# A change to a kernel

A Trainium2 kernel in raw Bass. Each change is traced through the code before it is run; then its result is given, and at the end why.

## The inputs

From the reference program:

~~~python
D_MODEL = 1024
BATCH = 1
SEQ = 512
DEPTH = 2
DEC_BATCH = 8
DEC_SEQ = 1
PAST_LEN = 2048
PAGE_SIZE = 128
N_META = 16
N_HEADS = 8
HEAD_DIM = 64
N_KV_HEADS = 4
GROUP = N_HEADS // N_KV_HEADS
ROT_DIM = HEAD_DIM // 4
ROPE_THETA = 500000.0
ATT_W = N_HEADS * HEAD_DIM
KV_W = N_KV_HEADS * HEAD_DIM
N_IDX_HEADS = 8
IDX_DIM = 64
IDX_ROT_DIM = IDX_DIM // 4
IDX_W_SCALE = (N_IDX_HEADS * IDX_DIM) ** -0.5
TOPK_MAX = 256
QBLOCK = 128
N_REC_HEADS = 4
REC_KEY_DIM = 128
REC_VAL_DIM = 128
REC_W = N_REC_HEADS * REC_KEY_DIM
REC_V = N_REC_HEADS * REC_VAL_DIM
REC_CHUNK = 64
D_FF = -(-8 * D_MODEL // (3 * 256)) * 256
EPS = 1e-6
SPLIT_SIZES = (ATT_W, KV_W, KV_W, N_IDX_HEADS * IDX_DIM, IDX_DIM, N_IDX_HEADS,
               REC_W, REC_W, REC_V, REC_V, D_MODEL, D_MODEL)
D_IN = sum(SPLIT_SIZES)
kernel_name = "meta_dsa_hgrn2_gated_hybrid_step"
_drawn_inputs = setup_inputs
def setup_inputs(seed: int = 0) -> dict:
    key = jax.random.key(seed)
    ks = jax.random.split(key, 24)
    f32 = jnp.float32
    n_pages = PAST_LEN // PAGE_SIZE
    n_pool = (DEC_BATCH * n_pages * 5) // 4
    def nrm(k, shape, scale):
        return jax.random.normal(k, shape, f32) * scale
    def gain(k, shape):
        return 1.0 + 0.01 * jax.random.normal(k, shape, f32)
    page_table = jax.random.permutation(ks[7], n_pool)[:DEC_BATCH * n_pages].reshape(DEC_BATCH, n_pages).astype(jnp.int32)
    return {
        "x_prompt": nrm(ks[0], (BATCH, SEQ, D_MODEL), 1.0),
        "x_sample": nrm(ks[1], (DEC_BATCH, DEC_SEQ, D_MODEL), 1.0),
        "cache_k": nrm(ks[2], (DEPTH, n_pool, PAGE_SIZE, N_KV_HEADS, HEAD_DIM), 1.0),
        "cache_v": nrm(ks[3], (DEPTH, n_pool, PAGE_SIZE, N_KV_HEADS, HEAD_DIM), 1.0),
        "cache_idx_k": nrm(ks[4], (DEPTH, n_pool, PAGE_SIZE, IDX_DIM), 1.0),
        "state_rec": nrm(ks[5], (DEPTH, DEC_BATCH, N_REC_HEADS, REC_KEY_DIM, REC_VAL_DIM), 0.5),
        "page_table": page_table,
        "meta_tokens": nrm(ks[6], (N_META, D_MODEL), 1.0),
        "w_in": nrm(ks[8], (DEPTH, D_MODEL, D_IN), D_MODEL ** -0.5),
        "norm_mix": gain(ks[9], (DEPTH, D_MODEL)),
        "q_norm": gain(ks[10], (DEPTH, HEAD_DIM)),
        "k_norm": gain(ks[11], (DEPTH, HEAD_DIM)),
        "lb_raw": nrm(ks[12], (DEPTH, REC_W), 0.1),
        "rec_norm": gain(ks[13], (DEPTH, REC_VAL_DIM)),
        "w_pa": nrm(ks[14], (DEPTH, ATT_W, D_MODEL), ATT_W ** -0.5),
        "w_pb": nrm(ks[15], (DEPTH, REC_V, D_MODEL), REC_V ** -0.5),
        "w_o": nrm(ks[16], (DEPTH, D_MODEL, D_MODEL), D_MODEL ** -0.5),
        "norm_ffn": gain(ks[17], (DEPTH, D_MODEL)),
        "w_gu": nrm(ks[18], (DEPTH, D_MODEL, 2 * D_FF), D_MODEL ** -0.5),
        "w_down": nrm(ks[19], (DEPTH, D_FF, D_MODEL), D_FF ** -0.5),
    }
def setup_inputs(seed=0):
    import zlib
    import numpy as np
    out = dict(_drawn_inputs(seed))
    spreads = {}
    factors = {'norm_mix': 4.014, 'q_norm': 8.0, 'k_norm': 5.218, 'rec_norm': 8.0, 'norm_ffn': 4.936}
    for name, (base, spread) in spreads.items():
        noise = np.random.default_rng([zlib.crc32(name.encode()), seed]).standard_normal(out[name].shape)
        drawn = base * np.exp(spread * noise) if base else spread * noise
        out[name] = __import__('jax').numpy.asarray(drawn.astype(out[name].dtype))
    for name, factor in factors.items():
        out[name] = (out[name] * factor).astype(out[name].dtype)
    return out
~~~

## The kernel

This version passes the check below. Parts that the changes do not touch are left out, as marked.

~~~python
def constants():
    import numpy as np
    P, T, TP = 128, 536, 528
    parts, where, at = [], {}, 0
    def add(name, a):
        nonlocal at
        full = np.zeros((P, a.shape[1]), np.float32)
        full[: a.shape[0]] = a
        where[name] = (at, a.shape[0], a.shape[1])
        parts.append(full)
        at += a.shape[1]
    i = np.arange(P)
# ... lines 13 to 49 left out
        half = 64 >> lev
# ... lines 51 to 54 left out
def build(nc, t, out):
# ... lines 56 to 60 left out
    ds = bass.ds
    P = 128
    DEPTH, DM, DFF = 2, 1024, 2816
    NP, NB = 512, 8
    META = 16
    TP = NP + META
    T = TP + NB
    HT = T // 2
    KT = DM // P
    NPOOL, PAGE, PAGES, PAST = 160, 128, 16, 2048
    TOPK_P, TOPK_S = 128, 256
# ... lines 72 to 77 left out
    SC_AT = [0, 0, 256, 640, 1152]
    COUNT = 1000
    HALVES = [64, 32, 16, 8, 4, 2, 1]
    A_TILES = [12, 8, 9, 10, 11, 4, 5, 6, 7, 0, 1, 2, 3]
    UA, UB, UC, UP, UO = 0, 16, 32, 48, 64
    HID = [12, 10]
    UG = [72, 112]
    UD = [96, 132]
    UNITS = 148
    OA, OB, OC, OP, OO = 0, 14, 30, 46, 62
    OG = [70, 102]
    OD = [94, 122]
    OUTS = 130
# ... lines 91 to 131 left out
    with ctx:
        def sb(name, shape, dt=f32):
            return ctx.enter_context(nc.sbuf_tensor(name, shape, dt))
        def sem(name):
            return ctx.enter_context(nc.semaphore(name))
        x = sb("x", [P, KT, T])
        normed = sb("normed", [P, 2, KT, T], f32r)
        raw = [sb(f"raw{i}", [P, 8, P]) for i in range(4)]
        w_hi = [sb(f"w_hi{i}", [P, 8, P], f32r) for i in range(2)]
# ... lines 141 to 149 stand in the diff
        pages_i = sb("pages_i", [P, 1], i32)
# ... lines 151 to 156 left out
        top8, top8b = top8_pair[:, 0, :], top8_pair[:, 1, :]
# ... lines 158 to 187 left out
        def place(name, shape, offset, dt=f32):
            n = 1
            for d in shape[1:]:
                n *= d
            n *= 1 if dt == u8 else 4
            assert offset + n <= size, (name, offset + n, size)
            return nc.alloc_sbuf_tensor_at(name, shape, dt, offset=base + offset)
        TB = T * 4
        A = place("proj_att", [P, 13, T], 0)
        PB0 = 29248
        B = place("proj_rec", [P, 16, T], PB0)
# ... lines 199 to 201 left out
        o = PB0 + 16 * TB
        tok = place("tok", [P, 5, 584], o); o_tok = o; o += 5 * 584 * 4
        k_dup = place("k_dup", [P, 2, T], o); o += 2 * TB
        sc = place("sc", [P, 1680], o); o_sc = o; o += 1680 * 4
# ... lines 206 to 211 stand in the diff
        code = place("code", [P, 129], o_p)
# ... lines 213 to 215 left out
        lists = place("lists", [P, 137], o_p + 4 * 544)
# ... lines 217 to 223 left out
        sq = place("sq", [P, 2, T], o_v)
        std = place("std", [P, T], o_v + 2 * TB)
        tmp = place("tmp", [P, 2, T], o_v + 3 * TB)
# ... lines 227 to 234 left out
        gate_out = place("gate_out", [P, 2, T], o_v + 3 * TB)
# ... lines 236 to 249 left out
        silu = place("silu", [P, T], 24 * TB)
# ... lines 251 to 254 left out
        acc = [ctx.enter_context(nc.psum_tensor(f"acc{i}", [P, 2, 512], f32)) for i in range(2)]
        work = [ctx.enter_context(nc.psum_tensor(f"work{i}", [P, 1024], f32)) for i in range(2)]
        def gate_in(e):
            return normed[:, 0, 2 * e:2 * e + 2, :].bitcast(f32)
        def pair(w):
            return w[:, :].rearrange("p (a b) -> p a b", a=2)[:, :, 0:HT]
        def halves(ap):
            return ap.rearrange("p (a b) -> p a b", a=2)
        def C(name, rows=None):
            at, r, c = where[name]
            return cst[0:(rows or r), at:at + c]
# ... lines 266 to 268 left out
        taken = [sem(f"taken{i}") for i in range(2)]
        filled = [sem(f"filled{i}") for i in range(2)]
        drained = [sem(f"drained{i}") for i in range(2)]
        qk_filled = [sem(f"qk_filled{i}") for i in range(2)]
# ... lines 273 to 286 stand in the diff
            eng.wait_ge(S[name], L * per + n)
        def hold(eng):
            eng.sem_inc(S["held"], 1)
        def slot_of(item):
            return ITEM[item] % 2
        def wait_filled(eng, L, item):
            eng.wait_ge(filled[ITEM[item] % 2], L * (ITEMS // 2) + ITEM[item] // 2 + 1)
            return work[ITEM[item] % 2][:, :]
        def wait_drained(eng, L, item):
            eng.wait_ge(drained[ITEM[item] % 2], L * (ITEMS // 2) + ITEM[item] // 2 + 2)
        class Order:
# ... lines 298 to 302 left out
            def settle(self):
                self.eng.wait_ge(self.s, self.L * self.per + self.n)
# ... lines 305 to 307 left out
        def wait_unit(eng, L, u):
            eng.wait_ge(unit_done, L * UNITS + u + 3)
        def take(ins, o):
            ins.then_inc(taken[o % 2], 1)
# ... lines 312 to 319 left out
        def _(sync):
# ... lines 321 to 325 left out
            sync.sem_inc(S["x_updated"], 1)
# ... lines 327 to 336 left out
            sync.dma_start(cst[:, :], csts[:, 0:t["resident"]]).then_inc(S["loads_ready"], 16)
# ... lines 338 to 343 stand in the diff
                    sync.dma_start(params[:, l, at:at + n], src.rearrange("(k p) -> p k", p=P),
                                   allow_slow_non_contiguous=True).then_inc(S["loads_ready"], 16)
                for at, src in ((16, t["q_norm"][l]), (17, t["k_norm"][l])):
                    for half in range(2):
                        sync.dma_start(params[64 * half:64 * half + 64, l, at:at + 1],
                                       src.rearrange("(p o) -> p o", o=1)).then_inc(S["loads_ready"], 16)
            with sync.Fori(0, DEPTH) as L:
                def load(u, q, slot, src, kt):
                    sync.wait_ge(hi_done, L * UNITS + u + 1)
                    sync.wait_ge(lo_done, L * UNITS + u + 1)
                    if isinstance(u, int):
                        hold(sync)
                    sync.dma_start(raw[slot][:, 0:kt, :], src).then_inc(raw_ready[slot], 16)
# ... lines 357 to 364 stand in the diff
                    load(n, n // 4, n % 4, cols(t["w_in"], tile * P), KT)
                for n in range(13, 16):
                    sync.wait_ge(lo_done, L * UNITS + n + 1)
# ... lines 368 to 457 left out
        def _(pool):
            pool.wait_ge(S["par_ready"], 1)
            with pool.Fori(0, DEPTH) as L:
                def rest(u, slot, kt):
                    s = slot % 2
                    pool.wait_ge(hi_done, L * UNITS + u + 5)
                    pool.tensor_tensor(w_lo[s][:, 0:kt, :], raw[slot][:, 0:kt, :], w_hi[s][:, 0:kt, :].bitcast(f32),
                                       ALU.subtract).then_inc(lo_done, 1)
# ... lines 466 to 521 left out
                for part in range(2):
# ... lines 523 to 525 left out
                    with pool.Fori(0, 4) as g:
                        for i in range(4):
                            rest(UD[part] + g * 4 + i, i, HID[part] // 2)
        @block.tensor
        def _(pe):
            ident = C("ident")
# ... lines 532 to 538 stand in the diff
                    pe.wait_ge(S["x_ready"], k - 1)
                for j, (r0, n) in enumerate(TILES_ALL):
                    mm = transpose(acc[k % 2][:, :, :].rearrange("p a b -> p (a b)")[:, r0:r0 + n],
                                   x_rows[0:n, j, k * P:(k + 1) * P])
                mm.then_inc(S["x_turned"], 1)
            with pe.Fori(0, DEPTH) as L:
# ... lines 545 to 549 left out
                def unit(u, s, kt, mov, k0, o, q, start=True, stop=True, fresh=None):
                    unit_part(u, s, 0, kt, kt, mov, k0, o, q, start, stop, fresh)
                def unit_part(u, s, k_at, k_end, kt, mov, k0, o, q, start=True, stop=True, fresh=None):
# ... lines 553 to 557 left out
                    for k in range(k_at, k_end):
                        if fresh is not None:
                            wait(pe, "normed_lo", L, NORMS * KT, fresh * KT + k + 1)
                        for w, part in ((w_hi, 0), (w_hi, 1), (w_lo, 0)):
                            for half in range(2):
                                mm = pe.matmul(acc[o][:, half, 0:HT], w[s][:, k, :],
                                               mov[:, part, k0 + k, half * HT:(half + 1) * HT],
                                               start=start and n == 0, stop=stop and n == 3 * kt - 1)
                            n += 1
                    if k_end == kt:
# ... lines 568 to 583 stand in the diff
                        unit(UA + g * 2 + i, i, KT, normed, 0, i, g)
                unit(12, 0, KT, normed, 0, 0, 6)
                pe.drain().then_inc(unit_done, 3)
# ... lines 587 to 899 left out
                hold(pe)
# ... lines 901 to 908 stand in the diff
                        for i in range(2):
                            unit(UG[part] + g * 2 + i, i, KT, normed, 0, i, OG[part] // 2 + g)
                    kt = HID[part] // 2
                    wait(pe, "hid_lo", L, 22, 12 if part == 0 else 22)
                    wait(pe, "hid_hi", L, 22, 12 if part == 0 else 22)
# ... lines 914 to 929 left out
        def _(act):
            for k in range(KT):
# ... lines 932 to 939 stand in the diff
            with act.Fori(0, DEPTH) as L:
                so = Order(act, S["scalar_order"], L, SCA)
# ... lines 942 to 975 stand in the diff
                        act.wait_ge(taken[0], L * (OUTS // 2) + 8)
                        act.wait_ge(taken[1], L * (OUTS // 2) + 8)
                    if m >= 2:
                        wait_filled(act, L, ("sumsq", order[m - 2]))
                    act.activation(sq[:, m % 2, :], A[:, order[m], :], ACT.Square).then_inc(S["qk_squares"], 1)
                qk_square(0)
                qk_square(1)
                for m, n in enumerate(order):
                    if m >= 1:
                        wait(act, "qk_normed", L, 6, m)
                    drain_to(halves(std[:, :]), ("sumsq", n), ACT.Sqrt, pair(work[slot_of(("sumsq", n))]),
                             scale=1.0 / 64, bias=eps[:, 0:1])
# ... lines 988 to 1012 left out
                split(UB, 0, UB // 4)
# ... lines 1014 to 1024 stand in the diff
                        m = (j - 1) * 8 + h
# ... lines 1026 to 1028 left out
                        drain_to(relu_buf(m, n, w), ("dots", j, h), ACT.Relu, work[slot_of(("dots", j, h))][0:n, 0:w])
                        if m >= 4 and m % 4 == 0:
                            rec_unit(m // 4 - 1)
# ... lines 1032 to 1047 stand in the diff
                        n, w = TILES[j][1], WIDTH[j]
# ... lines 1049 to 1100 left out
                for c, (r0, n) in enumerate(TILES):
                    for h in range(4):
                        act.activation(X1[:, h, r0:r0 + n], B[:, 4 + h, r0:r0 + n], ACT.Exp, scale=-1.0,
                                       bias=B[:, 4 + h, r0 + n - 1:r0 + n]).then_inc(S["k_exp"], 1)
# ... lines 1105 to 1120 left out
                for h in range(4):
                    if h >= 2:
                        wait(act, "rec_f", L, 4, h - 1)
                    drain_to(halves(rec_std[h % 2]), ("rec_sumsq", h), ACT.Sqrt, pair(work[slot_of(("rec_sumsq", h))]),
                             scale=1.0 / P, bias=eps[:, 0:1])
# ... lines 1126 to 1141 left out
                with act.Fori(0, KT // 2 - 1) as g:
                    for e in range(2):
                        merged_high(g, e)
# ... lines 1145 to 1170 stand in the diff
                act.wait_ge(filled[j % 2], DEPTH * (ITEMS // 2) + j // 2 + 1)
                if j >= 2:
                    act.wait_ge(S[f"y_stored{j % 2}"], 16 * (j // 2))
                else:
                    act.wait_ge(unit_done, DEPTH * UNITS + 2)
                act.activation(y_rows[0:n, j % 2, :], work[j % 2][0:n, :], ACT.Copy).then_inc(S["y_ready"], 1)
# ... lines 1177 to 1179 left out
        def _(vec):
            TT, TS, STT = vec.tensor_tensor, vec.tensor_scalar, vec.scalar_tensor_tensor
            vec.sem_inc(S["topk"], 1)
            vec.memset(eps[:, :], EPS).then_inc(S["setup"], 1)
# ... lines 1184 to 1195 stand in the diff
                TT(lb_tmp[:, l, :], raws[:, l, :], lb_tmp[:, 4, :], ALU.subtract).then_inc(S["setup"], 1)
            vec.wait_ge(S["setup"], 6)
            vec.drain().then_inc(S["masks_ready"], 1)
            vec.wait_ge(S["bounds_exp"], 1)
            TT(lb_tmp[:, 4, :], lb_tmp[:, 2, :], lb_tmp[:, 3, :], ALU.add).then_inc(S["setup"], 1)
            vec.wait_ge(S["setup"], 7)
            vec.reciprocal(lb_tmp[:, 5, :], lb_tmp[:, 4, :]).then_inc(S["setup"], 1)
            vec.wait_ge(S["setup"], 8)
            for l in range(2):
                TT(lb_tmp[:, l, :], lb_tmp[:, 2 + l, :], lb_tmp[:, 5, :], ALU.mult).then_inc(S["setup"], 1)
            vec.wait_ge(S["setup"], 10)
            TT(params[:, 0, 19:23], lb_tmp[:, 0, :], lb_tmp[:, 0, :], ALU.subtract).then_inc(S["setup"], 1)
            TT(lb_tmp[:, 4, :], lb_tmp[:, 0, :], lb_tmp[:, 1, :], ALU.add).then_inc(S["setup"], 1)
# ... lines 1209 to 1215 stand in the diff
            vec.wait_ge(S["setup"], 15)
# ... lines 1217 to 1253 stand in the diff
                    if m >= 2:
                        wait(vec, "roped", L, 11, m - 1)
                    drain_ins(TT(halves(tmp[0:rows, m % 2, :]), pair(ps)[0:rows], halves(rope[0:rows, 1, :]), ALU.mult),
                              ("rope", n))
                vec.wait_ge(S["rope_landed"], L * 16 + 16)
                for m, n in enumerate((12, 8, 9, 10, 11)):
                    rope_tile(n, m)
                def qk_norm(m):
# ... lines 1262 to 1265 left out
                    gain = par[:, 17:18] if n >= 4 else par[:, 16:17]
# ... lines 1267 to 1276 left out
                for p0 in (0, 64):
                    dst = q_idx[p0:p0 + 64, p0:p0 + 64].rearrange("p (b i s) -> p b i s", i=4, s=2)
# ... lines 1279 to 1311 left out
                vec.tensor_reduce(new_score[:, :], new_tmp[:, :], AX.X, ALU.add).then_inc(S["index_done"], 1)
# ... lines 1313 to 1319 left out
                    vec.tensor_reduce(sc_page[:, r * 16:r * 16 + 16], buf, AX.X, ALU.add).then_inc(S["index_done"], 1)
# ... lines 1321 to 1331 left out
                def decide(m):
# ... lines 1333 to 1335 left out
                    vo.settle()
                    hold(vec)
                    vo(vec.copy_predicated(limit[:, :], enough[:, :], trial[:, :]))
# ... lines 1339 to 1344 stand in the diff
                    dst = sc[0:n, SC_AT[j]:SC_AT[j] + w]
                    for h in range(8):
# ... lines 1347 to 1351 left out
                        else:
                            wait(vec, "dots_done", L, 32, m)
                            ins = STT(dst, relu_buf(m, n, w), wh, dst, ALU.mult, ALU.add)
                        ins.then_inc(S["dots_done"], 1)
# ... lines 1356 to 1361 stand in the diff
                    vo(TT(tail, tail, C("causal")[0:n, 0:w - r0], ALU.add))
                vo.settle()
# ... lines 1364 to 1369 left out
                vo(vec.tensor_tensor_scan(rank[:, :], C("ones")[:, 0:1].broadcast_to((P, 129)), equal[:, :], 0.0,
                                          ALU.mult, ALU.add))
# ... lines 1372 to 1384 left out
                vo(STT(unpicked[:, :], above[:, P:P + 1], 0.5, C("last_page"), ALU.is_lt, ALU.mult))
                vo(TT(code[:, :], code[:, :], above[:, :], ALU.mult))
# ... lines 1387 to 1400 stand in the diff
                vo.settle()
                for half in range(2):
                    vo(TS(slot_d[:, half, :], C("iota")[:, 0:P], first_slot[:, 0:1], float(half * P), ALU.subtract, ALU.add))
# ... lines 1404 to 1408 left out
                vo.settle()
                wait_drained(vec, L, "starts")
                for half in range(2):
# ... lines 1412 to 1423 stand in the diff
                        hold(vec)
# ... lines 1425 to 1429 left out
                        hold(vec)
# ... lines 1431 to 1436 stand in the diff
                    vo(TS(d1, d1, PICKED, NEG, ALU.is_gt, ALU.mult))
# ... lines 1438 to 1487 left out
                for r in range(4):
                    ps = wait_filled(vec, L, ("sel_dots", r))
                    dst = sel_s[:, :, :].rearrange("p a (b c) -> p (a b) c", c=8)[:, 4 * r:4 * r + 4, :]
# ... lines 1491 to 1525 left out
                for s in range(2):
                    for side in range(2):
                        src = (sel_o[:, :, :, :] if side == s else pso)[64 * side:64 * side + 64, :, :, 2 * s + side]
                        vec.tensor_copy(A[64 * side:64 * side + 64, s:4:2, TP:T], src).then_inc(S["att_ready"], 1)
# ... lines 1530 to 1535 stand in the diff
                    wait(vec, "forget", L, 9, 2 * h + 1)
                    TS(K[:, h, :], B[:, 4 + h, :], -1.0, 1.0, ALU.mult, ALU.add).then_inc(S["forget"], 1)
# ... lines 1538 to 1543 left out
                        vec.tensor_tensor_scan(lf, C("ones")[:, 0:n], lf, 0.0, ALU.mult, ALU.add)\
# ... lines 1545 to 1629 left out
                with vec.Fori(0, KT // 2) as g:
                    for e in range(2):
# ... lines 1632 to 1638 left out
                        vec.wait_ge(taken[1], L * (OUTS // 2) + OP // 2 + g * 2 + e + 2)
                        TT(mix[:, 0, :], mix[:, 0, :], mix[:, 1, :], ALU.add).then_inc(S["mixed"], 1)
                        vec.wait_ge(S["merged_hi"], L * 8 + g * 2 + e + 1)
                        TT(merged[:, 1, ds(g * 2 + e, 1), :].rearrange("p a t -> p (a t)"), mix[:, 0, :],
                           merged[:, 0, ds(g * 2 + e, 1), :].rearrange("p a t -> p (a t)").bitcast(f32), ALU.subtract)\
# ... lines 1644 to 1660 stand in the diff
                        vec.wait_ge(taken[1], L * (OUTS // 2) + OG[part] // 2 + g + 2)
                        TT(hidden[:, 1, ds(g, 1), :].rearrange("p a t -> p (a t)"), act_f[:, :],
                           hidden[:, 0, ds(g, 1), :].rearrange("p a t -> p (a t)").bitcast(f32), ALU.subtract)\
# ... lines 1664 to 1681 stand in the diff
         (2, 8, 1, 256), (2, 8, 1, 256), (2, 8, 1, 64), (2, 8, 4, 128, 128)]
# ... lines 1683 to 1705 left out
~~~

## The check

Each version is built for the chip and then run in the instruction-level simulator with its race detector on. The run must end, and the outputs must be finite and agree with the reference within bounds. A version can fail by a data race, a semaphore race, a deadlock, NaN or inf, wrong values, a read of memory that it has not written, or a refusal by the build. The simulator fills memory that was never written with NaN and refuses most reads of bytes that still belong to an earlier tile. The race detector takes semaphore waits and drains, with what follows from them, as order. Queue order serves between TensorE's matmuls and transposes, except in the row-tile case below; on another engine it does not order a compute instruction's write after an earlier compute instruction's read, whatever the distance. It also counts as data races, when nothing orders them, two engines on one PSUM bank and 32-partition quadrant, reads included; two matmuls from different row tiles of one tiling mode into one bank and quadrant; and two Pool instructions in which different Q7 cores both read or both write the same 16 partitions, the cores being counted from each operand's start partition. A wait on an engine's compute instruction covers its earlier compute instructions. Most reads of SBUF or PSUM bytes last written under another tensor's name are refused, padding included.

## Change 1, to the kernel above

~~~diff
--- before.py
+++ after.py
@@ -141,9 +141,9 @@
         w_lo = [sb(f"w_lo{i}", [P, 8, P], f32r) for i in range(2)]
         cst = sb("cst", [P, t["resident"]])
         level_mask = sb("level_mask", [P, 8, P], u8)
-        params = sb("params", [P, DEPTH, 27])
+        params = sb("params", [P, DEPTH + 1, 27])
         par = sb("par", [P, 27])
-        lb_tmp = sb("lb_tmp", [P, 6, 4])
+        mix_gain = sb("mix_gain", [P, KT])
         eps = sb("eps", [P, 1])
         state = sb("state", [P, 4, P])
         last_decay = sb("last_decay", [P, 4, 5])
@@ -206,6 +206,8 @@
         ki_dup = place("ki_dup", [P, T], o); o_ss = o; o += TB
         o += 7200
         o_v = o
+        lb_tmp = place("lb_tmp", [P, 6, 4], o_tok)
+        rnorm = place("rnorm", [P, T], o_ss + TB)
         k_sel = place("k_sel", [P, 16, 256], 6 * TB)
         v_sel = place("v_sel", [P, 16, 256], o_v)
         o_p = 6 * TB
@@ -273,14 +275,14 @@
         qk_drained = [sem(f"qk_drained{i}") for i in range(2)]
         S = {n: sem(n) for n in (
             "vector_order scalar_order gpsimd_order loads_ready x_landed x_ready par_ready squares squares_used "
-            "normed_f normed_hi normed_lo qk_squares qk_normed roped dup_landed ki_dup_landed rope_landed "
+            "normed_hi normed_lo square_sum rec_acted gate_acted silu_done up_scaled qk_squares qk_normed roped dup_landed ki_dup_landed rope_landed "
             "page_rows_ready pages_gathered0 pages_gathered1 index_done dots_done topk bounds_exp x_turned "
             "weights_ready count_ready count_done list_part mask_counts slots_ready flag_ready "
             "masks_ready setup rows_ready k_gathered v_gathered row_mask exps probs att_hi att_lo q_sel_ready "
             "sel_scores sel_exp sel_probs_ready sel_out att_ready tok_stored "
             "forget scores_cleared log_forget decay_sum lev_diff lev_exp lev_ready q_decayed decay_last k_exp k_decayed state_ready state_stored "
             "v_blk_ready s0_landed0 s0_landed1 s0_ready s0_stored rec_squares rec_f rec_hi rec_lo mixed merged_hi merged_lo "
-            "x_updated act_done hid_hi hid_lo layer_begun held y_ready y_stored0 y_stored1 "
+            "x_updated act_done hid_hi hid_lo held y_ready y_stored0 y_stored1 "
             "gate_spilled0 gate_spilled1 gate_back0 gate_back1").split()}
         NORMS = 2
         def wait(eng, name, L, per, n):
@@ -338,6 +340,8 @@
             sync.dma_start(level_f[:, :, :], t["levels"]).then_inc(S["loads_ready"], 16)
             pt = t["page_table"]
             sync.dma_start(pages_i[:, :], pt.rearrange("b (g o) -> (b g) o", o=1)).then_inc(S["loads_ready"], 16)
+            sync.dma_start(params[:, DEPTH, 0:KT], t["norm_mix"][DEPTH - 1].rearrange("(k p) -> p k", p=P),
+                           allow_slow_non_contiguous=True).then_inc(S["loads_ready"], 16)
             for l in range(DEPTH):
                 for at, src, n in ((0, t["norm_mix"][l], KT), (8, t["norm_ffn"][l], KT), (18, t["rec_norm"][l], 1),
                                    (19, t["lb_raw"][l], 4)):
@@ -357,8 +361,6 @@
                 def cols(w, col, lo=0, kt=KT):
                     return w[ds(L, 1), lo * P:(lo + kt) * P, ds(col, P)].rearrange("l (k p) n -> p (l k) n", p=P)
                 first = where["cos"][0]
-                sync.wait_ge(S["layer_begun"], L + 1)
-                hold(sync)
                 sync.dma_start(rope[:, :, :], csts[:, first:first + 2 * T].rearrange("p (a t) -> p a t", a=2))\
                     .then_inc(S["rope_landed"], 16)
                 for n, tile in enumerate(A_TILES):
@@ -532,7 +534,7 @@
             def transpose(dst, src):
                 k = src.shape[0]
                 return pe.transpose(dst, src, ident[0:k, 0:k])
-            pe.wait_ge(S["loads_ready"], 304)
+            pe.wait_ge(S["loads_ready"], 320)
             pe.wait_ge(S["x_landed"], 80)
             for k in range(KT):
                 if k >= 2:
@@ -568,16 +570,13 @@
                         mm.then_inc(unit_done, 1)
                 def norm(item, w):
                     ps = begin(item)
-                    for k in range(KT):
-                        wait(pe, "squares", L, NORMS * KT, w * KT + k + 1)
-                        for half in range(2):
-                            mm = pe.matmul(pair(ps)[:, half, :], C("ones"), sq[:, k % 2, half * HT:(half + 1) * HT],
-                                           start=k == 0, stop=k == KT - 1)
-                        if k < KT - 1:
-                            mm.then_inc(S["squares_used"], 1)
+                    wait(pe, "square_sum", L, NORMS, w + 1)
+                    for half in range(2):
+                        mm = pe.matmul(pair(ps)[:, half, :], C("ones"), std[:, half * HT:(half + 1) * HT],
+                                       start=True, stop=True)
                     finish(mm, item)
+                unit(UA, 0, KT, normed, 0, 0, 0, fresh=0)
                 norm("norm1", 0)
-                unit(UA, 0, KT, normed, 0, 0, 0, fresh=0)
                 unit(UA + 1, 1, KT, normed, 0, 1, 0)
                 with pe.Fori(1, 6) as g:
                     for i in range(2):
@@ -901,8 +900,8 @@
                 with pe.Fori(0, 4) as g:
                     for i in range(2):
                         unit(UO + g * 2 + i, i, KT, merged, 0, i, OO // 2 + g)
+                unit(UG[0], 0, KT, normed, 0, 0, OG[0] // 2, fresh=1)
                 norm("norm2", 1)
-                unit(UG[0], 0, KT, normed, 0, 0, OG[0] // 2, fresh=1)
                 unit(UG[0] + 1, 1, KT, normed, 0, 1, OG[0] // 2)
                 for part in range(2):
                     with pe.Fori(1 - part, HID[part]) as g:
@@ -932,8 +931,19 @@
                 act.wait_ge(S["x_turned"], k + 1)
                 act.activation(x[:, k, :], acc[k % 2][:, :, :].rearrange("p a b -> p (a b)")[:, 0:T], ACT.Copy)\
                     .then_inc(S["x_ready"], 1)
+            def gain_hi(k, gain):
+                act.activation(normed[:, 0, k, :], x[:, k, :], ACT.Copy, scale=gain).then_inc(S["normed_hi"], 1)
+            def square(k, L, w):
+                if k >= 2:
+                    act.wait_ge(S["squares_used"], L * (2 * (KT - 1)) + w * (KT - 1) + max(1, k - 2))
+                act.activation(sq[:, k % 2, :], x[:, k, :], ACT.Square).then_inc(S["squares"], 1)
             act.wait_ge(S["setup"], 1)
-            act.wait_ge(S["loads_ready"], 304)
+            act.wait_ge(S["loads_ready"], 320)
+            act.wait_ge(S["setup"], 20)
+            for k in range(KT - 1):
+                act.wait_ge(S["x_ready"], k + 1)
+                gain_hi(k, params[:, 0, k:k + 1])
+                square(k, 0, 0)
             act.wait_ge(S["masks_ready"], 2)
             act.wait_ge(S["x_ready"], KT)
             act.activation(lb_tmp[:, 2:4, :], lb_tmp[:, 0:2, :], ACT.Exp).then_inc(S["bounds_exp"], 1)
@@ -942,34 +952,22 @@
                 def drain_to(dst, item, func=ACT.Copy, src=None, **kw):
                     ps = wait_filled(act, L, item)
                     act.activation(dst, ps if src is None else src, func, **kw).then_inc(drained[slot_of(item)], 1)
-                def norm(item, w):
-                    if w == 0:
-                        act.wait_ge(S["x_updated"], L * 24 + 1)
-                    for k in range(KT):
-                        if w == 1:
-                            wait(act, "x_updated", L, 24, k + 2)
-                        else:
-                            act.wait_ge(S["rope_landed"], L * 16 + 16)
-                        if k >= 2:
-                            act.wait_ge(S["squares_used"], L * (2 * (KT - 1)) + w * (KT - 1) + k - 1)
-                        act.activation(sq[:, k % 2, :], x[:, k, :], ACT.Square).then_inc(S["squares"], 1)
-                    drain_to(halves(std[:, :]), item, ACT.Sqrt, pair(work[slot_of(item)]), scale=1.0 / DM, bias=eps[:, 0:1])
-                    for k in range(KT):
-                        wait(act, "normed_f", L, NORMS * KT, w * KT + k + 1)
-                        act.activation(normed[:, 0, k, :], tmp[:, k % 2, :], ACT.Copy).then_inc(S["normed_hi"], 1)
+                def root(item):
+                    drain_to(halves(rnorm[:, :]), item, ACT.Sqrt, pair(work[slot_of(item)]), scale=1.0 / DM, bias=eps[:, 0:1])
                 def split(u, slot, q, kt=KT):
                     act.wait_ge(raw_ready[slot], L * (UNITS // 4 * 16) + q * 16 + 16)
                     act.wait_ge(unit_done, L * UNITS + u + 1)
                     act.activation(w_hi[slot % 2][:, 0:kt, :], raw[slot][:, 0:kt, :], ACT.Copy).then_inc(hi_done, 1)
                 split(0, 0, 0)
+                act.wait_ge(S["x_updated"], L * 24 + 1)
+                act.wait_ge(S["x_ready"], KT)
+                gain_hi(KT - 1, mix_gain[:, KT - 1:KT])
                 split(1, 1, 0)
-                norm("norm1", 0)
-                for n, tile in enumerate(A_TILES):
-                    if n < 11:
-                        split(n + 2, (n + 2) % 4, (n + 2) // 4)
-                    wait_unit(act, L, n)
-                    take(act.activation(halves(A[:, tile, :]), acc[n % 2][:, :, 0:HT], ACT.Copy), n)
-                act.drain().then_inc(taken[1], 1)
+                square(KT - 1, L, 0)
+                split(2, 2, 0)
+                root("norm1")
+                for n in range(3, 13):
+                    split(n, n % 4, n // 4)
                 act.drain().then_inc(hi_done, 3)
                 def qk_square(m):
                     if m == 0:
@@ -1014,11 +1012,11 @@
                 split(UB + 1, 1, UB // 4)
                 def rec_unit(n):
                     split(UB + n + 2, (n + 2) % 4, (UB + n + 2) // 4)
-                    wait_unit(act, L, UB + n)
-                    if n == 0:
-                        wait(act, "index_done", L, 9, 9)
-                    take(act.activation(halves(B[:, n, :]), acc[n % 2][:, :, 0:HT],
-                                        (ACT.Silu, ACT.Sigmoid, ACT.Copy, ACT.Silu)[n // 4]), OB + n)
+                    act.wait_ge(taken[n % 2], L * (OUTS // 2) + (OB + n) // 2 + 2)
+                    hold(act)
+                    if n // 4 != 2:
+                        act.activation(B[:, n, :], B[:, n, :], (ACT.Silu, ACT.Sigmoid, None, ACT.Silu)[n // 4])\
+                            .then_inc(S["rec_acted"], 1)
                 for j in range(1, 5):
                     n = TILES[j][1]
                     for h in range(8):
@@ -1032,16 +1030,15 @@
                 for n in range(7, 16):
                     rec_unit(n)
                 def spill_gate(n):
-                    act.wait_ge(taken[n % 2], L * (OUTS // 2) + OC // 2 + n // 2 + 2)
+                    wait(act, "gate_acted", L, 16, n + 1)
                     hold(act)
                     act.dma_start(gate_dram[n // 2, :, n % 2, :], gate_out[:, n % 2, :])\
                         .then_inc(S[f"gate_spilled{n % 2}"], 16)
                 for n in range(16):
                     split(UC + n + 2, (n + 2) % 4, (UC + n + 2) // 4, KT if n < 14 else 4)
-                    wait_unit(act, L, UC + n)
-                    if n >= 2:
-                        act.wait_ge(S[f"gate_spilled{n % 2}"], L * 128 + 16 * (n // 2))
-                    take(act.activation(halves(gate_out[:, n % 2, :]), acc[n % 2][:, :, 0:HT], ACT.Sigmoid), OC + n)
+                    act.wait_ge(taken[n % 2], L * (OUTS // 2) + (OC + n) // 2 + 2)
+                    hold(act)
+                    act.activation(gate_out[:, n % 2, :], gate_out[:, n % 2, :], ACT.Sigmoid).then_inc(S["gate_acted"], 1)
                     spill_gate(n)
                 for n2 in range(4):
                     for j in range(5):
@@ -1145,26 +1142,37 @@
                 merge_next = KT
                 for e in range(2):
                     merged_high(KT // 2 - 1, e)
-                with act.Fori(0, 2) as g:
-                    for i in range(4):
-                        split(UO + g * 4 + i + 2, (i + 2) % 4, UO // 4 + g + (i + 2) // 4)
-                norm("norm2", 1)
+                for k in range(KT):
+                    if k < KT - 1:
+                        split(UO + k + 2, (k + 2) % 4, (UO + k + 2) // 4)
+                    wait(act, "x_updated", L, 24, k + 2)
+                    gain_hi(k, par[:, 8 + k:9 + k])
+                    if k == KT - 1:
+                        split(UO + k + 2, (k + 2) % 4, (UO + k + 2) // 4)
+                    square(k, L, 1)
+                root("norm2")
                 for part in range(2):
                     with act.Fori(0, HID[part] // 2) as g:
                         for e in range(2):
                             i = 2 * e
                             split(UG[part] + g * 4 + i + 2, (i + 2) % 4, UG[part] // 4 + g + (i + 2) // 4)
-                            wait_unit(act, L, UG[part] + g * 4 + i)
-                            act.activation(halves(silu[:, :]), acc[0][:, :, 0:HT], ACT.Silu).then_inc(taken[0], 1)
+                            act.wait_ge(taken[0], L * (OUTS // 2) + OG[part] // 2 + g * 2 + e + 2)
+                            act.activation(silu[:, :], silu[:, :], ACT.Silu).then_inc(S["silu_done"], 1)
                             split(UG[part] + g * 4 + i + 3, (i + 3) % 4, UG[part] // 4 + g + (i + 3) // 4)
                             act.wait_ge(S["act_done"], L * 22 + 12 * part + g * 2 + e + 1)
                             act.activation(hidden[:, 0, ds(g * 2 + e, 1), :].rearrange("p a t -> p (a t)"), act_f[:, :],
                                            ACT.Copy).then_inc(S["hid_hi"], 1)
-                    with act.Fori(0, 4 - part) as g:
-                        for i in range(4):
-                            split(UD[part] + g * 4 + i + 2, (i + 2) % 4, UD[part] // 4 + g + (i + 2) // 4)
-                split(UNITS - 2, 2, UNITS // 4 - 1)
-                split(UNITS - 1, 3, UNITS // 4 - 1)
+                    if part == 0:
+                        with act.Fori(0, 4) as g:
+                            for i in range(4):
+                                split(UD[part] + g * 4 + i + 2, (i + 2) % 4, UD[part] // 4 + g + (i + 2) // 4)
+                for k in range(KT - 1):
+                    for i in range(2):
+                        u = UD[1] + 2 * k + i + 2
+                        split(u, u % 4, u // 4)
+                    wait(act, "x_updated", L, 24, 16 + k + 2)
+                    gain_hi(k, mix_gain[:, k:k + 1])
+                    square(k, L + 1, 0)
                 so.end()
                 act.wait_ge(S["act_done"], L * 22 + 22)
             for j, (r0, n) in enumerate(TILES_ALL):
@@ -1184,12 +1192,12 @@
             vec.memset(q_idx[:, :], 0.0).then_inc(S["setup"], 1)
             vec.memset(q_sel[:, :, :, :], 0.0).then_inc(S["setup"], 1)
             vec.memset(row_base[:, :], 0.0)
-            vec.wait_ge(S["loads_ready"], 304)
+            vec.wait_ge(S["loads_ready"], 320)
             vec.tensor_copy(level_mask[:, :, :], level_f[:, :, :])
             vec.tensor_copy(pages_f[:, :], pages_i[:, :]).then_inc(S["par_ready"], 1)
             vec.wait_ge(S["par_ready"], 1)
             TS(page_base[:, :], pages_f[:, :], float(PAGE), 1.0, ALU.mult, ALU.add).then_inc(S["masks_ready"], 1)
-            raws = params[:, :, 19:23]
+            raws = params[:, 0:DEPTH, 19:23]
             TT(lb_tmp[:, 4, :], raws[:, 0, :], raws[:, 1, :], ALU.max).then_inc(S["setup"], 1)
             vec.wait_ge(S["setup"], 4)
             for l in range(2):
@@ -1209,7 +1217,7 @@
             vec.wait_ge(S["setup"], 12)
             TT(params[:, 1, 19:23], lb_tmp[:, 4, :], lb_tmp[:, 0, :], ALU.subtract).then_inc(S["setup"], 1)
             vec.wait_ge(S["setup"], 13)
-            TS(params[:, :, 23:27], params[:, :, 19:23], -1.0, 1.0, ALU.mult, ALU.add).then_inc(S["setup"], 1)
+            TS(params[:, 0:DEPTH, 23:27], params[:, 0:DEPTH, 19:23], -1.0, 1.0, ALU.mult, ALU.add).then_inc(S["setup"], 1)
             vec.wait_ge(S["setup"], 14)
             vec.wait_ge(S["par_ready"], 1)
             TS(page_rows_f[:, :], C("iota")[:, 0:4], 0.0, None, ALU.mult).then_inc(S["setup"], 1)
@@ -1217,37 +1225,51 @@
             for q in range(4):
                 TS(page_rows_f[:, q:q + 1], pages_f[:, :], 4.0, float(q), ALU.mult, ALU.add).then_inc(S["setup"], 1)
             vec.wait_ge(S["setup"], 19)
-            vec.wait_ge(S["x_ready"], KT)
+            def gain_lo(k, gain, L, w):
+                wait(vec, "normed_hi", L, NORMS * KT, w * KT + k + 1)
+                STT(normed[:, 1, k, :], x[:, k, :], gain, normed[:, 0, k, :].bitcast(f32), ALU.mult, ALU.subtract)\
+                    .then_inc(S["normed_lo"], 1)
+            def add_square(k, L, w):
+                wait(vec, "squares", L, NORMS * KT, w * KT + k + 1)
+                if k:
+                    if k >= 2:
+                        vec.wait_ge(S["squares_used"], L * (2 * (KT - 1)) + w * (KT - 1) + k - 1)
+                    TT(std[:, :], sq[:, 0, :] if k == 1 else std[:, :], sq[:, k % 2, :], ALU.add)\
+                        .then_inc(S["squares_used"], 1)
+            vec.tensor_copy(mix_gain[:, :], params[:, 0, 0:KT]).then_inc(S["setup"], 1)
+            for k in range(KT - 1):
+                gain_lo(k, params[:, 0, k:k + 1], 0, 0)
+                add_square(k, 0, 0)
             with vec.Fori(0, DEPTH) as L:
                 vo = Order(vec, S["vector_order"], L, VEC)
                 def drain_ins(ins, item):
                     ins.then_inc(drained[slot_of(item)], 1)
+                def sum_done(w):
+                    vec.wait_ge(S["squares_used"], L * (2 * (KT - 1)) + (w + 1) * (KT - 1))
+                    hold(vec)
+                    vec.drain().then_inc(S["square_sum"], 1)
+                def inverse_root(item):
+                    wait_drained(vec, L, item)
+                    vo(vec.reciprocal(rnorm[:, :], rnorm[:, :]))
+                    vo.settle()
+                def scaled(dst, n, u, o):
+                    wait_unit(vec, L, u)
+                    return TT(halves(dst), acc[n % 2][:, :, 0:HT], halves(rnorm[:, :]), ALU.mult)
+                gain_lo(KT - 1, mix_gain[:, KT - 1:KT], L, 0)
+                add_square(KT - 1, L, 0)
+                sum_done(0)
                 vo(vec.tensor_copy(par[:, :], params[:, ds(L, 1), :].rearrange("p a n -> p (a n)")))
+                vo(vec.tensor_copy(mix_gain[:, :], params[:, ds(L + 1, 1), 0:KT].rearrange("p a n -> p (a n)")))
                 for q in range(4):
                     vec.tensor_copy(page_rows[:, q:q + 1], page_rows_f[:, q:q + 1]).then_inc(S["page_rows_ready"], 1)
                 vec.wait_ge(S["page_rows_ready"], L * 8 + 4)
                 for q in range(4):
                     TS(page_rows_f[:, q:q + 1], page_rows_f[:, q:q + 1], float(NPOOL * 4), None, ALU.add)\
                         .then_inc(S["page_rows_ready"], 1)
-                vec.drain().then_inc(S["layer_begun"], 1)
-                vo.settle()
-                def norm(item, w):
-                    wait_drained(vec, L, item)
-                    vo(vec.reciprocal(std[:, :], std[:, :]))
-                    vo.settle()
-                    def rest(k):
-                        wait(vec, "normed_hi", L, NORMS * KT, w * KT + k + 1)
-                        TT(normed[:, 1, k, :], tmp[:, k % 2, :], normed[:, 0, k, :].bitcast(f32), ALU.subtract)\
-                            .then_inc(S["normed_lo"], 1)
-                    for k in range(KT):
-                        if k >= 2:
-                            wait(vec, "normed_lo", L, NORMS * KT, w * KT + k - 1)
-                        STT(tmp[:, k % 2, :], x[:, k, :], par[:, 8 * w + k:8 * w + k + 1], std[:, :], ALU.mult, ALU.mult)\
-                            .then_inc(S["normed_f"], 1)
-                        if k >= 1:
-                            rest(k - 1)
-                    rest(KT - 1)
-                norm("norm1", 0)
+                inverse_root("norm1")
+                for n, tile in enumerate(A_TILES):
+                    take(scaled(A[:, tile, :], n, n, n), n)
+                vec.drain().then_inc(taken[1], 1)
                 def rope_tile(n, m):
                     ps = wait_filled(vec, L, ("rope", n))
                     rows = 64 if n == 12 else P
@@ -1339,6 +1361,17 @@
                     if m < 31:
                         vo.settle()
                         vo(TS(trial[:, :], limit[:, :], 1 << (30 - m), None, ALU.bitwise_xor))
+                def rec_part(n):
+                    take(scaled(B[:, n, :], n, UB + n, OB + n), OB + n)
+                def gate_part(n):
+                    if n >= 2:
+                        vec.wait_ge(S[f"gate_spilled{n % 2}"], L * 128 + 16 * (n // 2))
+                        hold(vec)
+                    take(scaled(gate_out[:, n % 2, :], n, UC + n, OC + n), OC + n)
+                rest_parts = [(rec_part, n) for n in range(8, 16)] + [(gate_part, n) for n in range(16)]
+                def next_part():
+                    part, n = rest_parts.pop(0)
+                    part(n)
                 count_trial()
                 for j in range(1, 5):
                     n, w = TILES[j][1], WIDTH[j]
@@ -1356,6 +1389,8 @@
                         decide(m)
                         if m < 31:
                             count_trial()
+                        if m % 4 == 3:
+                            rec_part(m // 4)
                     wait(vec, "dots_done", L, 32, m + 1)
                     r0 = TILES[j][0]
                     tail = sc[0:n, SC_AT[j] + r0:SC_AT[j] + w]
@@ -1387,14 +1422,17 @@
                 vo.settle()
                 TS(unpicked[:, :], unpicked[:, :], NEG, None, ALU.mult).then_inc(S["flag_ready"], 1)
                 hold(vec)
-                with vec.Fori(0, 17) as r:
+                next_part()
+                for r in range(17):
                     vec.max(top8[:, :], code[:, :]).then_inc(S["list_part"], 1)
                     vec.wait_ge(S["list_part"], L * 51 + r * 3 + 1)
                     hold(vec)
-                    vec.tensor_copy(lists[:, ds(r * 8, 8)], top8[:, :]).then_inc(S["list_part"], 1)
+                    vec.tensor_copy(lists[:, r * 8:r * 8 + 8], top8[:, :]).then_inc(S["list_part"], 1)
                     vec.match_replace(code[:, :], top8[:, :], code[:, :], -1.0).then_inc(S["list_part"], 1)
                     vec.wait_ge(S["list_part"], L * 51 + r * 3 + 3)
                     hold(vec)
+                    if r % 3 == 2 or r == 16:
+                        next_part()
                 ps = wait_filled(vec, L, "starts")
                 vo(vec.tensor_copy(first_slot[:, :], ps[:, 0:1]))
                 drain_ins(vec.tensor_copy(lists[:, 136:137], ps[:, 0:1]), "starts")
@@ -1412,12 +1450,13 @@
                     TT(slot_b[:, :, half, :], slot_o[:, half:half + 1, :].broadcast_to((P, NB, P)),
                        C("page_row").unsqueeze(2).broadcast_to((P, NB, P)), ALU.mult).then_inc(S["slots_ready"], 1)
                 hold(vec)
+                next_part()
                 def score_tile(j):
                     return sc[0:TILES[j][1], SC_AT[j]:SC_AT[j] + WIDTH[j]]
                 for pair_no in range(2):
                     d0, d1 = score_tile(2 * pair_no + 1), score_tile(2 * pair_no + 2)
                     t0, t1 = top8[:, :], top8b[0:TILES[2 * pair_no + 2][1], :]
-                    with vec.Fori(0, TOPK_P // 8) as r:
+                    for r in range(TOPK_P // 8):
                         seen = L * (TOPK_P // 8 * 8) + pair_no * (TOPK_P // 8 * 4) + r * 4 + 1
                         vec.max(t0, d0).then_inc(S["topk"], 1)
                         vec.wait_ge(S["topk"], seen)
@@ -1431,6 +1470,8 @@
                         vec.match_replace(d1, t1, d1, PICKED).then_inc(S["topk"], 1)
                         vec.wait_ge(S["topk"], seen + 3)
                         hold(vec)
+                        if r % 2 == 1:
+                            next_part()
                     vec.wait_ge(S["topk"], L * (TOPK_P // 8 * 8) + (pair_no + 1) * (TOPK_P // 8 * 4) + 1)
                     hold(vec)
                     vo(TS(d0, d0, PICKED, NEG, ALU.is_gt, ALU.mult))
@@ -1530,6 +1571,8 @@
                 vec.drain().then_inc(drained[slot_of("sel_swap")], 1)
                 wait(vec, "att_ready", L, 4, 4)
                 wait_filled(vec, L, "sel_swap")
+                wait(vec, "rec_acted", L, 12, 12)
+                hold(vec)
                 for h in range(4):
                     TS(B[:, 4 + h, :], B[:, 4 + h, :], par[:, 23 + h:24 + h], par[:, 19 + h:20 + h], ALU.mult, ALU.add)\
                         .then_inc(S["forget"], 1)
@@ -1644,17 +1687,29 @@
                             .then_inc(S["merged_lo"], 1)
                         vec.wait_ge(S["merged_lo"], L * 8 + g * 2 + e + 1)
                         hold(vec)
-                with vec.Fori(0, 4) as g:
-                    for i in range(2):
-                        wait_unit(vec, L, UO + g * 2 + i)
-                        xk = x[:, ds(g * 2 + i, 1), :].rearrange("p a (b c) -> p (a b) c", b=2)
-                        TT(xk, acc[i][:, :, 0:HT], xk, ALU.add).then_inc(taken[i], 1)
-                        vec.drain().then_inc(S["x_updated"], 1)
-                norm("norm2", 1)
+                def norm_part(k, gain, L, w):
+                    gain_lo(k, gain, L, w)
+                    add_square(k, L, w)
+                def x_update(k, i):
+                    TT(halves(x[:, k, :]), acc[i][:, :, 0:HT], halves(x[:, k, :]), ALU.add).then_inc(taken[i], 1)
+                    vec.drain().then_inc(S["x_updated"], 1)
+                for k in range(KT):
+                    wait_unit(vec, L, UO + k)
+                    x_update(k, k % 2)
+                    if k:
+                        norm_part(k - 1, par[:, 8 + k - 1:8 + k], L, 1)
+                norm_part(KT - 1, par[:, 8 + KT - 1:8 + KT], L, 1)
+                sum_done(1)
+                inverse_root("norm2")
                 for part in range(2):
                     with vec.Fori(0, HID[part]) as g:
+                        wait_unit(vec, L, UG[part] + g * 2)
+                        TT(halves(silu[:, :]), acc[0][:, :, 0:HT], halves(rnorm[:, :]), ALU.mult).then_inc(taken[0], 1)
+                        vec.wait_ge(S["silu_done"], L * 22 + 12 * part + g + 1)
+                        hold(vec)
+                        TT(silu[:, :], silu[:, :], rnorm[:, :], ALU.mult).then_inc(S["up_scaled"], 1)
+                        vec.wait_ge(S["up_scaled"], L * 22 + 12 * part + g + 1)
                         wait_unit(vec, L, UG[part] + g * 2 + 1)
-                        vec.wait_ge(taken[0], L * (OUTS // 2) + OG[part] // 2 + g + 2)
                         TT(halves(act_f[:, :]), acc[1][:, :, 0:HT], halves(silu[:, :]), ALU.mult).then_inc(taken[1], 1)
                         vec.drain().then_inc(S["act_done"], 1)
                         vec.wait_ge(S["hid_hi"], L * 22 + 12 * part + g + 1)
@@ -1664,18 +1719,24 @@
                             .then_inc(S["hid_lo"], 1)
                         vec.wait_ge(S["hid_lo"], L * 22 + 12 * part + g + 1)
                         hold(vec)
-                    with vec.Fori(0, 4) as g:
-                        for i in range(2):
-                            wait_unit(vec, L, UD[part] + g * 4 + 2 * i + 1)
-                            xk = x[:, ds(g * 2 + i, 1), :].rearrange("p a (b c) -> p (a b) c", b=2)
-                            TT(xk, acc[i][:, :, 0:HT], xk, ALU.add).then_inc(taken[i], 1)
-                            vec.drain().then_inc(S["x_updated"], 1)
+                    if part == 0:
+                        with vec.Fori(0, 4) as g:
+                            for i in range(2):
+                                wait_unit(vec, L, UD[part] + g * 4 + 2 * i + 1)
+                                xk = x[:, ds(g * 2 + i, 1), :].rearrange("p a (b c) -> p (a b) c", b=2)
+                                TT(xk, acc[i][:, :, 0:HT], xk, ALU.add).then_inc(taken[i], 1)
+                                vec.drain().then_inc(S["x_updated"], 1)
+                for k in range(KT):
+                    wait_unit(vec, L, UD[1] + 2 * k + 1)
+                    x_update(k, k % 2)
+                    if k:
+                        norm_part(k - 1, mix_gain[:, k - 1:k], L + 1, 0)
                 if ITEM.get("none") is not None:
                     wait_filled(vec, L, "none")
                     hold(vec)
                     vec.drain().then_inc(drained[1], 1)
                 vo.end()
-_STEPS = (246, 10)
+_STEPS = (247, 10)
 _INS = ["x_prompt", "x_sample", "cache_k", "cache_v", "cache_idx_k", "state_rec", "page_table", "meta_tokens", "w_in",
         "norm_mix", "q_norm", "k_norm", "lb_raw", "rec_norm", "w_pa", "w_pb", "w_o", "norm_ffn", "w_gu", "w_down"]
 _OUTS = [(1, 512, 1024), (8, 1, 1024), (2, 1, 528, 256), (2, 1, 528, 256), (2, 1, 528, 64), (2, 1, 4, 128, 128),
~~~

### Trace

1. The hunks in order.
 - Buffers: `params` gains a third row; `mix_gain` [P, 8] is new; `lb_tmp` moves from its own buffer to `o_tok`; `rnorm` is new at `o_ss + TB`.
 - Semaphores: `normed_f` and `layer_begun` go; `square_sum`, `rec_acted`, `gate_acted`, `silu_done`, `up_scaled` come.
 - sync: one more DMA on `loads_ready` (304 to 320); the `layer_begun` wait before the `rope` load goes.
 - PE: waits for 320; `norm` is one matmul pair over `std`; the first unit moves before the norm, in UA and in UG.
 - act, set-up: `gain_hi`, `square`, a wait on `setup` 20, seven early chunks ahead of `bounds_exp`.
 - act, loop: `norm` becomes `root`; PSUM drains of A, B, gates and silu move to vec; `rec_acted`, `gate_acted`, `silu_done` are signalled; the next layer's chunks are made in the last down projection.
 - vec, set-up: waits for 320; slices `0:DEPTH`; `mix_gain` copy on `setup`; seven early `gain_lo`/`add_square`.
 - vec, loop: scaled drains, `rest_parts`, unrolled list and top-k loops, chunkwise norm2 and next norm1.
 - `_STEPS` becomes 247.

2. `loads_ready`. The added DMA contributes 16, and 304 + 16 = 320. PE, act and vec all use 320. The source `t["norm_mix"][DEPTH - 1]` has 1024 values, viewed as [128, 8], and the destination is `params[:, 2, 0:8]`. Shapes agree. The Trainium skill's DMA page says that only the full increment means the data landed, and 320 is the full sum. This closes.

3. `params[:, ds(L + 1, 1), 0:KT]` reads row 1 at L=0 and row 2 at L=1. Row 2 columns 0:8 are written by the new DMA. The bound arithmetic on `params[:, 0:DEPTH, 23:27]` never touches row 2's unwritten columns. This closes.

4. Set-up on vec, counting `setup`:
 - `memset(eps)` 1, `memset(q_idx)` 2, `memset(q_sel)` 3; `memset(row_base)` has no increment.
 - `TT(lb_tmp[:, 4, :], ... ALU.max)` 4, and `vec.wait_ge(S["setup"], 4)` agrees.
 - Two subtractions bring 6; `vec.wait_ge(S["setup"], 6)` agrees, then `vec.drain().then_inc(S["masks_ready"], 1)`.
 - Then `vec.wait_ge(S["bounds_exp"], 1)`.
 - Only afterwards: the add 7, reciprocal 8, two products 10, two more 12, 13, 14, `page_rows_f` 15, four more 19, and the new `tensor_copy(mix_gain)` 20.
 So the value 20 is reached only by vec's last increment of `setup`, and everything from 7 up is behind the wait on `bounds_exp`.

5. Set-up on act after the change, in program order:
 - eight copies of `acc` into `x`, each after `x_turned`, incrementing `x_ready`;
 - `act.wait_ge(S["setup"], 1)`;
 - `act.wait_ge(S["loads_ready"], 320)`;
 - `act.wait_ge(S["setup"], 20)`;
 - seven rounds of `gain_hi` and `square`;
 - `act.wait_ge(S["masks_ready"], 2)`, `act.wait_ge(S["x_ready"], KT)`;
 - `act.activation(lb_tmp[:, 2:4, :], ..., ACT.Exp).then_inc(S["bounds_exp"], 1)`.
 Question: who can raise `bounds_exp` to 1 before vec passes its wait? The printed increment is this Exp alone. It stands behind the wait for `setup` 20, and act's instructions go through its own stream in order.

6. Test of the circle. act at `setup` 20 needs vec's copy of `mix_gain`. vec's copy needs `bounds_exp` 1. `bounds_exp` 1 needs act past `setup` 20. At that time `setup` stands at 6. Could another engine supply the remaining 14? Vec's exact ladder 4, 6, 7, 8, 10, 12, 13, 14, 15, 19 is met completely by vec's own increments, so a second source would make those waits meaningless; the counts leave no room for one. Of vec's counts, act in the earlier code waited only for `setup` 1, then `masks_ready` 2. The latter is met by `page_base` (1) and the drain at `setup` 6 (2), both before vec's `bounds_exp` wait, so the old circle was open. The new wait closes it.

7. Could vec reach the circle late because of something else? vec's waits before `bounds_exp` are `loads_ready` 320, `par_ready` 1 and its own `setup` values. All are met. PE passes `loads_ready` 320, `x_landed` 80 and the transposes; `x_ready` reaches 8 since act's copies precede its stop. Both engines therefore arrive at their waits on every schedule.

8. The early chunks, had they run. `square(k, 0, 0)` for k=2 waits `squares_used` 1, for k=3 also `max(1, 1)` = 1, for k=4 it waits 2. Vec's add for k=1 gives `squares_used` 1 after reading both `sq` slots, so k=2 and k=3 may overwrite slots 0 and 1. k=4 reuses slot 0, read by the k=2 add, which makes the count 2. This agrees. For seven adds per norm and two norms per layer, 14 per layer equals `2 * (KT - 1)`.

9. `lb_tmp` at `o_tok` needs only survive set-up: written by vec and by act's Exp, read by vec before its loop. Whether the set-up staging tensors `x_rows` or `level_f` share those bytes stands in left-out lines; nothing can be decided on it. The `rope` load without `layer_begun` likewise depends on where `rope` lies, which is also left out. Either could be a possible race, not a shown one.

10. `rnorm` takes bytes `o_ss + TB` to `o_ss + 2*TB`, 2144 of the 7200 reserved after `ki_dup`. The neighbours in that reserve are left out. It is written by act's Sqrt on `root`, then inverted by vec after `wait_drained`, then settled with `vo.settle()` before `scaled` reads it. The producer order is sound.

11. Counts in the loop. `rec_part` runs for n 0 to 7 at m = 3, 7, ..., 31. `rest_parts` holds 8 + 16 = 24. Calls: one before the list loop, r = 2, 5, 8, 11, 14 and 16 in it (6), one after slots, and 8 for each of two top-k pairs (16): 24. `rec_acted` counts 12 per layer, n in 0..7 and 12..15, matching `wait(vec, "rec_acted", L, 12, 12)`. Each `scaled` operation has one PSUM input and one SBUF input, which is legal on VectorE by the Trainium skill's PSUM page. These close.

12. FFN: `silu_done` reaches 22 per layer (12 + 10), one per g, matching `L * 22 + 12 * part + g + 1`. `up_scaled` likewise. Act's `taken[0]` wait uses `g * 2 + e + 2`, vec's increment for that tile. This closes.

13. Weighing. The placement questions in step 9 are only possible faults. The circle in steps 4 to 7 is certain, lies in set-up before the layer loop, and needs no particular timing: act waits for `setup` 20 while vec waits for `bounds_exp` 1, each owed by the other. The forecast is a deadlock.

Verdict before the run: it deadlocks (chance of passing: 2 in 100).

### Result

The version deadlocked.

~~~text
DeadlockException: Deadlock detected!
simulate(): machine quiescent with 13 timeline(s) still parked — deadlock:
  Core 0: DVE waits for ACT, ACT waits for DVE.
  The program has branches, so an instruction said to be still to come may never run.
  Core 0: DVE is stuck at I-7876 (TensorTensor, kernel.py:1208): bounds_exp (Sem145) is 0 and must be >= 1. ACT I-5775 (Activation, kernel.py:949) would add 1, but comes 16 instructions after I-5747, where ACT is stuck.
[cut]
~~~

## Trying a fix

Step 6 of the trace found this circle. DVE at I-7876, the add after `vec.wait_ge(S["bounds_exp"], 1)`, sees 0; ACT I-5775 is the Exp, stuck behind I-5747, which fits `act.wait_ge(S["setup"], 20)`. The repair issues the Exp first. The message is cut after these lines.

~~~diff
--- before.py
+++ after.py
@@ -940,4 +940,7 @@
             act.wait_ge(S["setup"], 1)
             act.wait_ge(S["loads_ready"], 320)
+            act.wait_ge(S["masks_ready"], 2)
+            act.wait_ge(S["x_ready"], KT)
+            act.activation(lb_tmp[:, 2:4, :], lb_tmp[:, 0:2, :], ACT.Exp).then_inc(S["bounds_exp"], 1)
             act.wait_ge(S["setup"], 20)
             for k in range(KT - 1):
@@ -945,7 +948,4 @@
                 gain_hi(k, params[:, 0, k:k + 1])
                 square(k, 0, 0)
-            act.wait_ge(S["masks_ready"], 2)
-            act.wait_ge(S["x_ready"], KT)
-            act.activation(lb_tmp[:, 2:4, :], lb_tmp[:, 0:2, :], ACT.Exp).then_inc(S["bounds_exp"], 1)
             with act.Fori(0, DEPTH) as L:
                 so = Order(act, S["scalar_order"], L, SCA)
~~~

The Exp now needs only `masks_ready` 2, which vec reaches at `setup` 6, and act's own `x_ready` 8. Vec can then climb to `setup` 20 and release the early chunks, which stay behind that wait, as does the loop's read of `mix_gain`. No count or byte changes. The remaining risk is a second fault hidden until now, likely in the placement of `lb_tmp` or `rnorm`, or in the `rope` load that lost its wait. Chance of passing: 66 in 100.

The patched version passed the check.

The pass confirms that issuing the Exp first opens the circle; the patched version was not run on a chip. The Exp does not need only the two counts named above: it also stays behind act's waits for `setup` 1 and `loads_ready` 320, and neither count depends on `bounds_exp`. The patch cures the fault and keeps the whole change. The early chunks stay behind the change's own wait for `setup` 20, though they read `params` and not `mix_gain`, so they do not overlap DVE's bound arithmetic. The forecast's doubts about placement raised no failure.

## Why change 1 failed

The message shows the rule: each engine runs its own stream in order, and a wait blocks what follows it, the increment that another engine needs included. Before the change nothing ahead of the Exp depended on `bounds_exp`. The Trainium skill's page on debugging hangs lists unsatisfiable semaphore waits as a cause of hangs, so a chip would hang too (not run).

The trace in hindsight. The forecast was right, and by the real cause: steps 4 to 6 decided it, and they hold.

Step 9 rested on left-out lines: the `rope` load without `layer_begun`, and `lb_tmp` at `o_tok`. Both stand unchanged in the patched version, so the check accepted them. Step 10 left the neighbours of `rnorm` open, likewise accepted. The failing run stopped in set-up, so it tested none of steps 10 to 12; the patched version ran through them and passed.

To carry over. When a change adds or moves a wait, list the increments that the wait needs and check that none sits, directly or through other engines, behind a wait for something that the waiting engine issues only later.
